# Encoder layer with pooling, gated and convolution branches, projection and normalisation

A Trainium2 kernel in Tile, and a series of changes to it. Each change is traced through the code, then its result is given.

The kernel walks three blocks of 128-token tiles, and for each block it runs eight groups of input projections in `mm3`, which forms each float32 product from `hi` and `lo` halves with three TensorE matmuls accumulated in PSUM. Weights and activations pass through four `stage` slots, are split by ScalarE and VectorE, and sit in six-slot `whi` and `wlo` rings and in the `xhi` and `xlo` tiles. ScalarE, VectorE and GpSimd turn the projections into the pooling, gated and convolution branches, which `store` writes feature-major to the DRAM tiles `mixd`. The last part multiplies each stored tile by `w_out`, adds the scaled residual and normalises each row. Issue order comes from a modelled clock: `after` queues work on a heap, `poll` releases it between matmuls, and tracked dependencies between tiles supply the waits among the engines.

## The inputs

The reference program's inputs, by name, type and shape:

~~~text
x_prompt: float32 [1, 2048, 1024]
x_sample: float32 [8, 16, 1024]
state_pool: float32 [1, 8, 15, 256]
state_conv: float32 [1, 8, 30, 384]
w_in: float32 [1, 1024, 2816]
pool_w: float32 [1, 4, 64, 64]
pool_scale: float32 [1, 256]
gmlp_ln_g: float32 [1, 384]
gmlp_ln_b: float32 [1, 384]
gmlp_w: float32 [1, 4, 128, 128]
gmlp_b: float32 [1, 4, 128]
conv_w: float32 [1, 31, 384]
conv_b: float32 [1, 384]
conv_ln_g: float32 [1, 384]
conv_ln_b: float32 [1, 384]
conv_pw_w: float32 [1, 384, 384]
conv_pw_b: float32 [1, 384]
w_out: float32 [1, 1024, 1024]
b_out: float32 [1, 1024]
ln_g: float32 [1, 1024]
ln_b: float32 [1, 1024]
~~~

## The kernel

This version passes the check below.

~~~python
import heapq
from contextlib import ExitStack
import concourse.bass as bass
import concourse.tile as tile
from concourse import mybir
from concourse._compat import with_exitstack
from concourse.masks import make_identity
F32 = mybir.dt.float32
F32R = mybir.dt.float32r
AF = mybir.ActivationFunctionType
ALU = mybir.AluOpType
D = 1024
P = 128
KT = D // P
SEQ = 2048
NB, TS = 8, 16
NTILE = SEQ // P + 1
POOLC, CONVC = 15, 30
TAPS = 31
ALPHA = 2.0 ** 0.25
EPS = 1e-5
COL = {"a": 0, "ga": 256, "u": 512, "v": 896, "gb": 1280, "c1": 1664, "c2": 2048, "gc": 2432}
GROUPS = [
    [("c2", 0), ("c1", 0), ("c2", 1)],
    [("c1", 1), ("c2", 2), ("c1", 2)],
    [("ga", 0), ("a", 0)],
    [("ga", 1), ("a", 1)],
    [("v", 0), ("v", 1), ("v", 2)],
    [("gb", 0), ("gb", 1), ("gb", 2)],
    [("u", 0), ("u", 1), ("u", 2)],
    [("gc", 0), ("gc", 1), ("gc", 2)],
]
BLOCKS = [list(range(0, 6)), list(range(6, 12)), list(range(12, 17))]
TMAX = 768
RING, STAGE = 6, 4
TAILQ = 9
START = 6.0
WARM = 8
STEP = 3.9
CST = {}
_n = 0
for _name, _w in [("cb", 3), ("clg", 3), ("clb", 3), ("pwb", 3), ("psc", 2), ("bs", 4), ("bss", 4),
                  ("invw", 2), ("mask", 2), ("cnt", 32), ("cw", 3 * TAPS)]:
    CST[_name] = (_n, _n + _w)
    _n += _w
NCST = _n
def splits(total):
    tiles = total // P
    n = -(-tiles // 3)
    out, t = [], 0
    for i in range(n):
        w = -(-(tiles - t) // (n - i))
        out.append((t * P, w * P))
        t += w
    return out
@with_exitstack
def encoder_kernel(ctx: ExitStack, tc: tile.TileContext, a):
    nc = tc.nc
    PS = bass.MemoryType.PSUM
    const = ctx.enter_context(tc.tile_pool(name="const", bufs=1))
    core = ctx.enter_context(tc.tile_pool(name="core", bufs=1))
    psm = ctx.enter_context(tc.tile_pool(name="psm", bufs=6, space=PS))
    pst = ctx.enter_context(tc.tile_pool(name="pst", bufs=2, space=PS))
    dram = ctx.enter_context(tc.tile_pool(name="dram", bufs=1, space=bass.MemoryType.DRAM))
    ctx.enter_context(tc.manual_schedule())
    class Clock:
        pe = START
        dve = 0.0
        seq = 0
    events, fill = [], []
    def after(us, fn):
        Clock.seq += 1
        heapq.heappush(events, (Clock.pe + us, Clock.seq, fn))
    def run_fill():
        while fill and Clock.dve < Clock.pe - 0:
            fill.pop(0)[1]()
    def drain(tag=None):
        while fill and (tag is None or any(t == tag for t, _ in fill)):
            fill.pop(0)[1]()
    def poll(us):
        Clock.pe += us
        while events and events[0][0] <= Clock.pe:
            heapq.heappop(events)[2]()
        run_fill()
    def flush():
        while events:
            heapq.heappop(events)[2]()
    class Vector:
        def __getattr__(self, name):
            fn = getattr(nc.vector, name)
            def call(*args, **kw):
                size = kw["in_"] if name.startswith("bn") else kw["out"] if "out" in kw else args[0]
                n = 1
                for d in size.shape[1:]:
                    n *= d
                over = 0.13 if name == "scalar_tensor_tensor" else 0.07
                Clock.dve += over + 1.05 * n / (1920 if name == "tensor_scalar" else 960)
                return fn(*args, **kw)
            return call
    vec = Vector()
    warm = const.tile([P, 1], F32, name="warm")
    nc.vector.memset(warm, 0.0)
    nc.scalar.activation(out=warm, in_=warm, func=AF.Silu)
    mhalf = const.tile([P, 1], F32, name="mhalf")
    nc.gpsimd.memset(mhalf, -0.5)
    onec = const.tile([P, 1], F32, name="onec")
    nc.gpsimd.memset(onec, 1.0)
    eps = const.tile([P, 1], F32, name="eps")
    nc.gpsimd.memset(eps, EPS)
    ring = {}
    def split(hi, lo, src, then=None):
        nc.scalar.copy(hi, src)
        def low():
            vec.tensor_tensor(out=lo, in0=src, in1=hi.bitcast(F32), op=ALU.subtract)
            if then is not None:
                then()
        if ring.get("ready"):
            after(1.0, low)
        else:
            low()
    def stage():
        return core.tile([P, TMAX], F32, tag="stage", bufs=STAGE, name="stage")
    class Piece:
        def __init__(self, key, src, cols):
            self.key, self.n, self.cols = key, src.shape[1], cols
            self.st = stage()[:, :self.n * cols].rearrange("p (k c) -> p k c", k=self.n)
            nc.sync.dma_start(out=self.st, in_=src)
        def split(self, then=None):
            hi = core.tile([P, 2, 384], F32R, tag="whi", bufs=RING, name="whi")
            lo = core.tile([P, 2, 384], F32R, tag="wlo", bufs=RING, name="wlo")
            split(hi[:, :self.n, :self.cols], lo[:, :self.n, :self.cols], self.st, then)
            ring.setdefault(self.key, []).append((hi, lo))
    def wslice(key, k, c0, n):
        hi, lo = ring[key][k // 2]
        return hi[:, k % 2, c0:c0 + n], lo[:, k % 2, c0:c0 + n]
    def mm3(outs, kdim=KT, hook=None):
        for k in range(kdim):
            for ps, lhs, rhs in outs:
                lh, ll = lhs(k)
                rh, rl = rhs(k)
                nc.tensor.matmul(ps, lh, rh, start=(k == 0), stop=False)
                nc.tensor.matmul(ps, lh, rl, start=False, stop=False)
                nc.tensor.matmul(ps, ll, rh, start=False, stop=(k == kdim - 1))
            if hook is not None:
                hook(k)
            poll(sum(3 * (o[0].shape[-1] / 2400 + 0.0025) for o in outs))
        Clock.dve = max(Clock.dve, Clock.pe)
    gofs = []
    o = 0
    for g in GROUPS:
        gofs.append(o)
        o += len(g) * P * KT
    def w_in(key, g):
        w = len(GROUPS[g]) * P
        v = a["w_in"][:, gofs[g]:gofs[g] + KT * w].rearrange("p (k c) -> p k c", k=KT)
        return [lambda k0=k0: Piece(key, v[:, k0:k0 + 2, :], w) for k0 in range(0, KT, 2)]
    xhi = [None] * (KT // 2)
    xlo = [None] * (KT // 2)
    class XRow:
        def __init__(self, b, k, mid=None):
            self.k, self.T = k, len(BLOCKS[b]) * P
            t0 = BLOCKS[b][0] * P
            self.st = stage()[:, :self.T]
            src = a["xT"][k * P:(k + 1) * P, t0:t0 + self.T]
            if mid is None:
                nc.sync.dma_start(out=self.st, in_=src)
            else:
                nc.sync.dma_start(out=self.st[:, :384], in_=src[:, :384])
                mid()
                nc.sync.dma_start(out=self.st[:, 384:], in_=src[:, 384:])
        def split(self, then=None, halves=False):
            kp, h = divmod(self.k, 2)
            if h == 0:
                xhi[kp] = core.tile([P, 2, TMAX], F32R, tag=f"xhi{kp}", name=f"xhi{kp}")
                xlo[kp] = core.tile([P, 2, TMAX], F32R, tag=f"xlo{kp}", name=f"xlo{kp}")
            for t in (slice(0, 384), slice(384, self.T)) if halves else (slice(0, self.T),):
                split(xhi[kp][:, h, t], xlo[kp][:, h, t], self.st[:, t], then)
    def xslice(k, t0, n):
        return xhi[k // 2][:, k % 2, t0:t0 + n], xlo[k // 2][:, k % 2, t0:t0 + n]
    wz = const.tile([P, 512], mybir.dt.bfloat16, name="wz")
    nc.gpsimd.memset(wz, 0.0)
    wps = pst.tile([P, 512], F32, tag="tr", name="wps")
    for _ in range(WARM):
        nc.tensor.matmul(wps, wz[:, 0:P], wz, start=True, stop=True)
    wg = w_in((0, 0), 0)
    wv = a["w_in"][:, 0:KT * 384].rearrange("p (k c) -> p k c", k=KT)
    w0 = stage().rearrange("p (k c) -> p k c", k=2)
    whi0 = core.tile([P, 2, 384], F32R, tag="whi", bufs=RING, name="whi")
    wlo0 = core.tile([P, 2, 384], F32R, tag="wlo", bufs=RING, name="wlo")
    ring[0, 0] = [(whi0, wlo0)]
    rows = []
    for k in range(2):
        rows.append(XRow(0, k, lambda k=k: nc.sync.dma_start(out=w0[:, k, :], in_=wv[:, k, :])))
    w1 = wg[1]()
    for k in range(2):
        nc.vector.tensor_copy(whi0[:, k, :], w0[:, k, :])
        nc.vector.tensor_tensor(out=wlo0[:, k, :], in0=w0[:, k, :], in1=whi0[:, k, :].bitcast(F32),
                                op=ALU.subtract)
        rows[k].split(halves=True)
    w1.split()
    for k in range(2, KT, 2):
        rows = [XRow(0, k), XRow(0, k + 1)]
        if k < 6:
            w1 = wg[k // 2 + 1]()
        for r in rows:
            r.split()
        if k < 6:
            w1.split()
    cst = const.tile([P, NCST], F32, name="cst")
    nc.sync.dma_start(out=cst, in_=a["cst"])
    def C(name, j=0, n=1):
        return cst[:, CST[name][0] + j:CST[name][0] + j + n]
    ident = const.tile([P, P], F32, name="ident")
    make_identity(nc, ident)
    ones = const.tile([P, P], F32R, name="ones")
    nc.scalar.activation(out=ones, in_=ident, func=AF.Identity, scale=0.0, bias=onec)
    onef = ones.bitcast(F32)
    cw = const.tile([P, 3 * TAPS], F32, name="cw")
    nc.vector.tensor_scalar_mul(cw, C("cw", 0, 3 * TAPS), 0.5)
    cp = ctx.enter_context(tc.tile_pool(name="convp", bufs=1))
    tmp_cm = tc.tile_pool(name="tmp", bufs=1, reuse_waits="tile")
    tmp = tmp_cm.__enter__()
    vg = tmp.tile([P, 384], F32, name="vg")
    vb = tmp.tile([P, 384], F32, name="vb")
    wss = tmp.tile([P, 4, P], F32, name="wss_c")
    wst = [tmp.tile([P, 4, P], F32R, name=f"wst{x}") for x in ("hi", "lo")]
    pw = [tmp.tile([P, 2, P], F32R, name=f"poolw{x}") for x in ("hi", "lo")]
    nc.gpsimd.memset(wss, 0.0)
    def load_v():
        nc.sync.dma_start(out=vg, in_=a["gmlp_ln_g"].partition_broadcast(P))
        nc.sync.dma_start(out=vb, in_=a["gmlp_ln_b"].partition_broadcast(P))
        w = raw("wst0", 4)
        nc.sync.dma_start(out=w, in_=a["gw"])
        after(10, lambda: keep_lower(w))
        after(14, lambda: split(*wst, w))
    def raw(name, n):
        return tmp.tile([P, TMAX // P, 384], F32, tag="wide", name=name).rearrange(
            "p a b -> p (a b)")[:, :n * P].rearrange("p (n t) -> p n t", t=P)
    def load_pool():
        w = raw("pw0", 2)
        nc.gpsimd.memset(w, 0.0)
        for j in range(2):
            for h in range(2):
                r = slice(h * 64, h * 64 + 64)
                nc.sync.dma_start(out=w[r, j, r], in_=a["pool_w"][2 * j + h])
        after(8, lambda: split(*pw, w))
    def load_small():
        for i in range(NB):
            r = slice(i * TS, (i + 1) * TS)
            nc.sync.dma_start(out=wss[r, :, r], in_=a["gw"][0:TS, :, 0:TS])
    def keep_lower(w):
        nc.gpsimd.affine_select(out=w, in_=w, compare_op=ALU.is_ge, fill=0.0, base=0,
                                pattern=[[0, 4], [1, P]], channel_multiplier=-1)
    after(12, load_pool)
    after(24, load_v)
    after(130, load_small)
    after(145, lambda: keep_lower(wss))
    mixd = [dram.tile([P, D], F32, name=f"mix{i}") for i in range(NTILE)]
    stored = {}
    def store(q, j, src):
        nc.sync.dma_start(out=mixd[q][:, j * P:j * P + src.shape[1]], in_=src)
        stored[q] = stored.get(q, 0) + src.shape[1]
    halo_a = const.tile([P, 2, POOLC], F32, name="halo_a")
    halo_c = const.tile([P, 3, CONVC], F32, name="halo_c")
    nc.gpsimd.memset(halo_a, 0.0)
    nc.gpsimd.memset(halo_c, 0.0)
    exts = cp.tile([P, 3, NB, CONVC + TS], F32, name="cexts")
    aexts = tmp.tile([P, 2, NB, POOLC + TS], F32, name="aexts")
    def load_states():
        for j in range(3):
            nc.sync.dma_start(out=exts[:, j, :, 0:CONVC], in_=a["state_conv"][j * P:(j + 1) * P])
        for j in range(2):
            nc.sync.dma_start(out=aexts[:, j, :, 0:POOLC], in_=a["state_pool"][j * P:(j + 1) * P])
    def double_states():
        nc.gpsimd.tensor_scalar(exts[:, :, :, 0:CONVC], exts[:, :, :, 0:CONVC], 2.0, 0.0,
                                op0=ALU.mult, op1=ALU.add)
    after(240, load_states)
    after(255, double_states)
    def stats(src, npiece, nm, then):
        st = const.tile([P, npiece, 6], F32, tag=f"st{npiece}", bufs=4, name=nm + "st")
        for i in range(npiece):
            vec.bn_stats(out=st[:, i, :], in_=src(i))
        mv = const.tile([P, 2], F32, tag="mv", bufs=4, name=nm + "mv")
        vec.bn_aggr(out=mv, in_=st.rearrange("p a b -> p (a b)"))
        def rest():
            r = rstd(mv, nm)
            after(1.2, lambda: then(*r))
        after(1.0, rest)
    def rstd(mv, nm):
        rs = const.tile([P, 1], F32, tag="rs", bufs=4, name=nm + "rs")
        nc.gpsimd.tensor_scalar(rs, mv[:, 1:2], 1.0, EPS, op0=ALU.mult, op1=ALU.add)
        nc.gpsimd.tensor_tensor(out=rs, in0=rs, in1=mhalf, op=ALU.pow)
        nm_ = const.tile([P, 1], F32, tag="nm", bufs=4, name=nm + "nm")
        nc.gpsimd.tensor_scalar(nm_, mv[:, 0:1], rs, -1.0, op0=ALU.mult, op1=ALU.mult)
        return rs, nm_
    def normalise(out, src, rs, nm_):
        nc.scalar.activation(out=out, in_=src, func=AF.Identity, scale=rs, bias=nm_)
    pwhi = const.tile([P, 3, 384], F32R, name="pwhi")
    pwlo = const.tile([P, 3, 384], F32R, name="pwlo")
    def load_pw():
        st = [stage()[:, :384] for _ in range(3)]
        for k in range(3):
            nc.sync.dma_start(out=st[k], in_=a["conv_pw_w"][k * P:(k + 1) * P, :])
        for k in range(3):
            split(pwhi[:, k, :], pwlo[:, k, :], st[k])
    conv_state = {}
    def prompt_width(b):
        return min(len(BLOCKS[b]), SEQ // P - BLOCKS[b][0]) * P
    def c_in(b, todo, wkey, hook=None):
        T, Tp = len(BLOCKS[b]) * P, prompt_width(b)
        runs, pss = [], {}
        for what, j, c0 in todo:
            if what == "c2":
                drain(j)
                ext = cp.tile([P, CONVC + TMAX], F32, tag=f"cext{j}", name=f"cext{j}")
                conv_state[(b, "ext", j)] = ext
                nc.gpsimd.tensor_copy(ext[:, 0:CONVC], halo_c[:, j, :])
            for t0, n in splits(T):
                ps = psm.tile([P, 512], F32, tag="mm", name="ps_c")
                pss[(what, j, t0)] = ps
                runs.append((ps[:, :n], lambda k, c0=c0: wslice(wkey, k, c0, P),
                             lambda k, t0=t0, n=n: xslice(k, t0, n)))
        if len(todo) > 1:
            mm3(runs)
        for what, j, c0 in todo:
            ext = conv_state[(b, "ext", j)]
            for t0, n in splits(T):
                if len(todo) == 1:
                    mm3([runs.pop(0)], hook=hook if t0 > 0 else None)
                ps = pss[(what, j, t0)]
                m = max(min(n, Tp - t0), 0)
                pieces = []
                if m > 0:
                    pieces.append((ext[:, CONVC + t0:CONVC + t0 + m], ps[:, :m]))
                if m < n:
                    pieces.append((exts[:, j, :, CONVC:], ps[:, m:n].rearrange("p (b t) -> p b t", b=NB)))
                for e, p in pieces:
                    if what == "c2":
                        nc.scalar.activation(out=e, in_=p, func=AF.Tanh, scale=0.5)
                    else:
                        vec.scalar_tensor_tensor(out=e, in0=e, scalar=1.0, in1=p,
                                                       op0=ALU.add, op1=ALU.mult)
            if what == "c1":
                nc.gpsimd.tensor_copy(halo_c[:, j, :], ext[:, Tp:Tp + CONVC])
                if conv_state.get("held") is None:
                    conv(b, j)
                else:
                    conv_state["held"].append(lambda j=j: conv(b, j))
    def conv(b, j):
        T, Tp = len(BLOCKS[b]) * P, prompt_width(b)
        ext = conv_state[(b, "ext", j)]
        acc = cp.tile([P, TMAX], F32, tag=f"acc{j}", name=f"acc{j}")
        conv_state[(b, "acc", j)] = acc
        parts = [(acc[:, 0:Tp], lambda k: ext[:, k:k + Tp])]
        if T > Tp:
            parts.append((acc[:, Tp:T].rearrange("p (b t) -> p b t", b=NB),
                          lambda k: exts[:, j, :, k:k + TS]))
        def tap(k, out, src):
            w = cw[:, j * TAPS + k:j * TAPS + k + 1]
            if k == 0:
                vec.tensor_scalar(out, src(k), w, C("cb", j), op0=ALU.mult, op1=ALU.add)
            else:
                vec.scalar_tensor_tensor(out=out, in0=src(k), scalar=w, in1=out, op0=ALU.mult, op1=ALU.add)
        for k in range(TAPS):
            for out, src in parts:
                fill.append((j, lambda k=k, out=out, src=src: tap(k, out, src)))
        if T > Tp:
            def states():
                ns = cp.tile([P, 384], F32, tag="s", bufs=2, name="ncs")[:, :(1 + NB) * CONVC]
                ns = ns.rearrange("p (i t) -> p i t", t=CONVC)
                nc.scalar.mul(ns[:, 0, :], ext[:, Tp:Tp + CONVC], 0.5)
                nc.scalar.mul(ns[:, 1:, :], exts[:, j, :, TS:TS + CONVC], 0.5)
                nc.sync.dma_start(out=a["o_conv_p"][j * P:(j + 1) * P], in_=ns[:, 0, :])
                nc.sync.dma_start(out=a["o_conv_s"][j * P:(j + 1) * P], in_=ns[:, 1:, :])
            after(90, states)
    def c_gate(b, todo, wkey, hook=None):
        T = len(BLOCKS[b]) * P
        runs = []
        for j, c0 in todo:
            if j == 0:
                conv_state[(b, "sg")] = cp.tile([P, 3, TMAX], F32, tag="sgc", name="sgc")
            for t0, n in splits(T):
                ps = psm.tile([P, 512], F32, tag="mm", name="ps_gc")
                runs.append((ps[:, :n], lambda k, c0=c0: wslice(wkey, k, c0, P),
                             lambda k, t0=t0, n=n: xslice(k, t0, n)))
        if len(todo) > 1:
            mm3(runs, hook=hook)
        sg = conv_state[(b, "sg")]
        for j, c0 in todo:
            for t0, n in splits(T):
                r = runs.pop(0)
                if len(todo) == 1:
                    mm3([r], hook=hook if t0 > 0 else None)
                nc.scalar.activation(out=sg[:, j, t0:t0 + n], in_=r[0], func=AF.Silu)
    def tail_steps(b):
        st = {}
        def add3(x, y, name):
            s = cp.tile([P, 384], F32, tag="s", bufs=2, name=name)[:, :x.shape[1]]
            vec.tensor_tensor(out=s, in0=x, in1=y[0], op=ALU.add)
            vec.tensor_tensor(out=s, in0=s, in1=y[1], op=ALU.add)
            return s
        def sums(i, t0, n):
            x = [conv_state[(b, "acc", j)][:, t0:t0 + n] for j in range(3)]
            x = add3(x[0], x[1:], "csum")
            hi = cp.tile([P, 384], F32R, tag=f"shi{i}", name="shi")[:, :n]
            lo = cp.tile([P, 384], F32R, tag=f"slo{i}", name="slo")[:, :n]
            split(hi, lo, x)
            st["sum", i] = (hi, lo)
        def centre(i, t0, n):
            ps = pst.tile([P, 384], F32, tag="tr", name="ps_mean")[:, :n]
            for x, first in zip(st["sum", i], (True, False)):
                nc.tensor.matmul(ps, ones, x, start=first, stop=not first)
            def go():
                sq = cp.tile([P, 3, 384], F32, tag="mixs", name="csq")
                for j in range(3):
                    vec.scalar_tensor_tensor(out=d[:, j, t0:t0 + n], in0=ps, scalar=-1.0 / 384,
                                             in1=conv_state[(b, "acc", j)][:, t0:t0 + n],
                                             op0=ALU.mult, op1=ALU.add)
                    nc.scalar.activation(out=sq[:, j, :n], in_=d[:, j, t0:t0 + n], func=AF.Square)
                def total():
                    st["sq", i] = add3(sq[:, 0, :n], [sq[:, j, :n] for j in (1, 2)], "csqs")
                after(1.0, total)
            after(0.4, go)
        def variance(i, t0, n):
            ps = pst.tile([P, 384], F32, tag="tr", name="ps_var")
            nt = n // P
            def one(t):
                nc.tensor.matmul(ps[:, t:t + 1], st["sq", i][:, t * P:(t + 1) * P], onef[:, 0:1],
                                 start=True, stop=True)
                if t + 1 < nt:
                    after(0.2, lambda: one(t + 1))
                else:
                    after(0.4, go)
            v = const.tile([P, 3], F32, tag="cvar", bufs=2, name="cvar")[:, :nt]
            rb = cp.tile([P, 384], F32, tag="s", bufs=2, name="crs").rearrange("p (i t) -> p i t", t=P)
            st["rs", i] = rb
            def go():
                nc.scalar.activation(out=v, in_=ps[:, :nt], func=AF.Identity, scale=1.0 / 384, bias=eps)
                nc.gpsimd.tensor_tensor(out=v, in0=v, in1=mhalf.to_broadcast([P, nt]), op=ALU.pow)
                after(1.2, wide)
            def wide():
                for t in range(nt):
                    nc.scalar.activation(out=rb[:, t, :], in_=onef, func=AF.Identity, scale=v[:, t:t + 1])
            one(0)
        def scale(i, t0, n):
            ps = pst.tile([P, 384], F32, tag="tr", name="ps_rstd")
            for t in range(n // P):
                nc.tensor.transpose(ps[:, t * P:(t + 1) * P], st["rs", i][:, t, :], ident)
            def go():
                for j in range(3):
                    vec.tensor_tensor(out=d[:, j, t0:t0 + n], in0=d[:, j, t0:t0 + n], in1=ps[:, :n], op=ALU.mult)
            after(0.4, go)
        def gate(t0, n, j):
            s = cp.tile([P, 384], F32, tag="s", bufs=2, name="s")
            hi = cp.tile([P, 384], F32R, tag=f"shi{j}", name="shi")
            lo = cp.tile([P, 384], F32R, tag=f"slo{j}", name="slo")
            nc.scalar.activation(out=s[:, :n], in_=d[:, j, t0:t0 + n], func=AF.Silu,
                                 scale=C("clg", j), bias=C("clb", j))
            split(hi[:, :n], lo[:, :n], s[:, :n])
            st["s", t0, j] = (hi, lo)
        def pointwise(t0, n, j):
            nt = n // P
            if j == 0:
                st["m", t0] = cp.tile([P, 3, 3, P], F32, tag="mixs", bufs=1, name="mixs")
            m = st["m", t0]
            sg = conv_state[(b, "sg")]
            ps = psm.tile([P, 512], F32, tag="mm", name="ps_pw")
            mm3([(ps[:, :n], lambda k: (pwhi[:, k, j * P:(j + 1) * P], pwlo[:, k, j * P:(j + 1) * P]),
                  lambda k: (st["s", t0, k][0][:, :n], st["s", t0, k][1][:, :n]))], 3)
            vec.scalar_tensor_tensor(
                out=m[:, :nt, j, :], scalar=C("pwb", j), op0=ALU.add, op1=ALU.mult,
                in0=ps[:, :n].rearrange("p (i t) -> p i t", t=P),
                in1=sg[:, j, t0:t0 + n].rearrange("p (i t) -> p i t", t=P))
            if j == 2:
                for i in range(nt):
                    after(2, lambda i=i: store(BLOCKS[b][t0 // P + i], 5, m[:, i].rearrange("p j t -> p (j t)")))
        todo = splits(len(BLOCKS[b]) * P)
        d = cp.tile([P, 3, TMAX], F32, tag="dc", name="dc")
        for step in (sums, centre):
            for i, (t0, n) in enumerate(todo):
                yield lambda: step(i, t0, n)
        held, conv_state["held"] = conv_state["held"], None
        for fn in held:
            fn()
        for i, (t0, n) in enumerate(todo):
            yield lambda: variance(i, t0, n)
            yield None
            yield lambda: scale(i, t0, n)
        for t0, n in todo:
            for j in range(3):
                yield lambda: gate(t0, n, j)
            for j in range(3):
                yield lambda: pointwise(t0, n, j)
    def spread(steps, every=STEP):
        def go():
            try:
                fn = next(steps)
            except StopIteration:
                return
            if fn is not None:
                fn()
            after(every, go)
        go()
    b_state = {}
    def b_v(b, wkey, hook=None):
        tiles = BLOCKS[b]
        zb = tmp.tile([P, TMAX // P, 384], F32, tag="wide", name="zb")
        b_state[b] = zb
        i = 0
        while i < len(tiles):
            run = [q for q in tiles[i:i + 3] if q < NTILE - 1] or [tiles[i]]
            sample = run[0] == NTILE - 1
            if len(run) > 1:
                vn = tmp.tile([P, 3, 384], F32, tag="vn", bufs=2, name="vn")
            else:
                vn = tmp.tile([P, 384], F32, tag="yb", bufs=2, name="vn1").rearrange("p (r c) -> p r c", r=1)
            for r, q in enumerate(run):
                ps = psm.tile([P, 512], F32, tag="mm", name="ps_v")
                t0 = (i + r) * P
                mm3([(ps[:, :384], lambda k: xslice(k, t0, P), lambda k: wslice(wkey, k, 0, 384))],
                    hook=hook if i + r == len(tiles) - 1 else None)
                def norm(rs, nm_, o=vn[:, r, :], ps=ps):
                    normalise(o, ps[:, :384], rs, nm_)
                    def gain():
                        nc.gpsimd.tensor_tensor(out=o, in0=o, in1=vg, op=ALU.mult)
                        nc.gpsimd.tensor_tensor(out=o, in0=o, in1=vb, op=ALU.add)
                    after(0.8, gain)
                stats(lambda _: ps[:, :384], 1, "v", norm)
            if sample:
                after(7, lambda vn=vn: nc.sync.dma_start(out=a["o_v"], in_=vn[:, 0, :]))
            def mix(h, i=i, n=len(run), vn=vn, sample=sample):
                c = slice(h * 96, (h + 1) * 96)
                if n == 3:
                    v = [tmp.tile([P, 384], F32R, tag=x, bufs=2, name=x)[:, :n * 96]
                         .rearrange("p (r c) -> p r c", c=96) for x in ("vhi", "vlo")]
                    split(*v, vn[:, :, c])
                    terms = [(wst[0], v[0]), (wst[0], v[1]), (wst[1], v[0])]
                else:
                    ws = [wss] if sample else [w.bitcast(F32) for w in wst]
                    terms = [(w, vn[:, :n, c]) for w in ws]
                def product():
                    ps = psm.tile([P, 512], F32, tag="mm", name="ps_z")
                    pv = ps[:, :n * 96].rearrange("p (r c) -> p r c", c=96)
                    for w, x in terms:
                        nc.tensor.matmul(pv, w[:, h, :], x, start=w is terms[0][0] and x is terms[0][1],
                                         stop=w is terms[-1][0] and x is terms[-1][1])
                    nc.scalar.activation(out=zb[:, i:i + n, h * 96:(h + 1) * 96], in_=pv, func=AF.Identity,
                                         bias=C("bss" if sample else "bs", h), scale=1.0)
                after(4, product)
            for h in range(4):
                after(8 + 1.5 * h, lambda h=h, mix=mix: mix(h))
            i += len(run)
    def b_gate(b, wkey, hook=None):
        zb = b_state[b]
        for i in range(len(BLOCKS[b])):
            ps = psm.tile([P, 512], F32, tag="mm", name="ps_gb")
            mm3([(ps[:, :384], lambda k: xslice(k, i * P, P), lambda k: wslice(wkey, k, 0, 384))],
                hook=hook if i == len(BLOCKS[b]) - 1 else None)
            sg = tmp.tile([P, 384], F32, tag="sg", bufs=4, name="sgb")
            nc.scalar.activation(out=sg, in_=ps[:, :384], func=AF.Silu)
            after(11, lambda i=i, sg=sg: nc.gpsimd.tensor_tensor(out=zb[:, i, :], in0=zb[:, i, :], in1=sg,
                                                                op=ALU.mult))
    def b_u(b, wkey, hook=None):
        zb = b_state[b]
        for i, q in enumerate(BLOCKS[b]):
            ps = psm.tile([P, 512], F32, tag="mm", name="ps_u")
            mm3([(ps[:, :384], lambda k: xslice(k, i * P, P), lambda k: wslice(wkey, k, 0, 384))],
                hook=hook if i == len(BLOCKS[b]) - 1 else None)
            def out(ps=ps, i=i, q=q):
                yb = tmp.tile([P, 384], F32, tag="yb", bufs=2, name="yb")
                vec.tensor_tensor(out=yb, in0=ps[:, :384], in1=zb[:, i, :], op=ALU.mult)
                def turn():
                    tp = pst.tile([P, 384], F32, tag="tr", name="tp_b")
                    for j in range(3):
                        nc.tensor.transpose(tp[:, j * P:(j + 1) * P], yb[:, j * P:(j + 1) * P], ident)
                    st = tmp.tile([P, 384], F32, tag="yt", bufs=2, name="yt")
                    after(0.4, lambda: nc.scalar.copy(st, tp))
                    after(2.4, lambda: store(q, 2, st))
                after(3, turn)
            if i < 3:
                after(4, out)
            else:
                out()
    a_state = {}
    def a_gate(b, j, wkey, c0, hook=None):
        T = len(BLOCKS[b]) * P
        sg = tmp.tile([P, TMAX], F32, tag="sga", bufs=2, name="sga")
        a_state[j] = sg
        for t0, n in splits(T):
            ps = psm.tile([P, 512], F32, tag="mm", name="ps_ga")
            mm3([(ps[:, :n], lambda k: wslice(wkey, k, c0, P), lambda k: xslice(k, t0, n))],
                hook=hook if t0 > 0 else None)
            nc.scalar.activation(out=sg[:, t0:t0 + n], in_=ps[:, :n], func=AF.Silu)
    def a_main(b, j, wkey, c0, hook=None):
        T, Tp = len(BLOCKS[b]) * P, prompt_width(b)
        ext = tmp.tile([P, 1152], F32, tag="vn", bufs=2, name="aext")[:, :POOLC + TMAX]
        nc.gpsimd.tensor_copy(ext[:, 0:POOLC], halo_a[:, j, :])
        for t0, n in splits(T):
            ps = psm.tile([P, 512], F32, tag="mm", name="ps_a")
            mm3([(ps[:, :n], lambda k: wslice(wkey, k, c0, P), lambda k: xslice(k, t0, n))],
                hook=hook if t0 > 0 else None)
            m = max(min(n, Tp - t0), 0)
            if m > 0:
                nc.scalar.copy(ext[:, POOLC + t0:POOLC + t0 + m], ps[:, :m])
            if m < n:
                nc.scalar.copy(aexts[:, j, :, POOLC:], ps[:, m:n].rearrange("p (b t) -> p b t", b=NB))
        nc.gpsimd.tensor_copy(halo_a[:, j, :], ext[:, Tp:Tp + POOLC])
        d = tmp.tile([P, 1152], F32, tag="vn", bufs=2, name="dpool")
        def windows(x, s1, s2, out, L, first):
            cur, w, bufs_ = x, 1, [s1, s2]
            for step in range(1 if j == 0 else 3):
                lo = 2 * w - 1
                dst = bufs_[step % 2]
                vec.tensor_tensor(out=dst(lo, L), in0=cur(lo, L), in1=cur(lo - w, L - w), op=ALU.add)
                cur, w = dst, 2 * w
            dst = s2 if cur is s1 else s1
            vec.scalar_tensor_tensor(out=dst(POOLC, L), in0=cur(POOLC - w, L - w), scalar=C("mask", j),
                                           in1=cur(POOLC, L), op0=ALU.mult, op1=ALU.add)
            if first:
                vec.tensor_tensor(out=dst(POOLC, POOLC + 16), in0=dst(POOLC, POOLC + 16),
                                        in1=C("cnt", 16 * j, 16), op=ALU.mult)
            vec.scalar_tensor_tensor(out=out, in0=dst(POOLC, L), scalar=C("invw", j), in1=x(POOLC, L),
                                           op0=ALU.mult, op1=ALU.subtract)
        wide = tmp.tile([P, TMAX // P, 384], F32, tag="wide", name="s12").rearrange("p a b -> p (a b)")
        s1, s2 = wide[:, 0:POOLC + TMAX], wide[:, POOLC + TMAX:2 * (POOLC + TMAX)]
        windows(lambda p, q: ext[:, p:q], lambda p, q: s1[:, p:q], lambda p, q: s2[:, p:q],
                d[:, 0:Tp], POOLC + Tp, b == 0)
        if T > Tp:
            r1, r2 = (tmp.tile([P, 384], F32, tag="sg", bufs=4, name=nm)[:, :NB * (POOLC + TS)]
                      .rearrange("p (b t) -> p b t", b=NB) for nm in ("r1", "r2"))
            windows(lambda p, q: aexts[:, j, :, p:q], lambda p, q: r1[:, :, p:q], lambda p, q: r2[:, :, p:q],
                    d[:, Tp:T].rearrange("p (b t) -> p b t", b=NB), POOLC + TS, False)
            def states():
                nc.sync.dma_start(out=a["o_pool_p"][j * P:(j + 1) * P], in_=ext[:, Tp:Tp + POOLC])
                nc.sync.dma_start(out=a["o_pool_s"][j * P:(j + 1) * P], in_=aexts[:, j, :, TS:TS + POOLC])
            after(4, states)
        sg = a_state[j]
        st = {}
        def halve(t0, n):
            st["d", t0] = [tmp.tile([P, 384], F32R, tag=x, bufs=2, name=x)[:, :n] for x in ("vhi", "vlo")]
            split(*st["d", t0], d[:, t0:t0 + n])
        def mix(t0, n):
            ps = psm.tile([P, 512], F32, tag="mm", name="ps_pool")
            hi, lo = st["d", t0]
            nc.tensor.matmul(ps[:, :n], pw[0][:, j, :], hi, start=True, stop=False)
            nc.tensor.matmul(ps[:, :n], pw[0][:, j, :], lo, start=False, stop=False)
            nc.tensor.matmul(ps[:, :n], pw[1][:, j, :], hi, start=False, stop=True)
            y = tmp.tile([P, 384], F32, tag="yt", bufs=2, name="ya")
            vec.scalar_tensor_tensor(out=y[:, :n], in0=ps[:, :n], scalar=C("psc", j),
                                           in1=sg[:, t0:t0 + n], op0=ALU.mult, op1=ALU.mult)
            for i in range(n // P):
                after(2, lambda i=i: store(BLOCKS[b][t0 // P + i], j, y[:, i * P:(i + 1) * P]))
        for i, (t0, n) in enumerate(splits(T)):
            after(7 + 2 * i, lambda t0=t0, n=n: halve(t0, n))
            after(13.5 + 2 * i, lambda t0=t0, n=n: mix(t0, n))
    class Loader:
        def __init__(self, jobs):
            self.jobs, self.out, self.used = list(jobs), [], 0
            self.start()
        def start(self):
            while self.jobs and self.used + self.jobs[0][1] <= STAGE:
                fn, w = self.jobs.pop(0)
                self.used += w
                self.out.append((fn(), w))
        def next(self, n=1):
            for _ in range(n):
                if self.out:
                    job, w = self.out.pop(0)
                    job.split(lambda w=w: self.free(w))
        def free(self, w):
            self.used -= w
            self.start()
        def hook(self, plan):
            return lambda k: self.next(plan.get(k, 0))
    LASTB, LASTG = len(BLOCKS) - 1, len(GROUPS) - 1
    def group_work(b, g, hook):
        key, group = (b, g), GROUPS[g]
        what = group[0][0]
        if what in ("v", "gb", "u"):
            {"v": b_v, "gb": b_gate, "u": b_u}[what](b, key, hook)
        elif what in ("c1", "c2"):
            todo = [(w, j, c * P) for c, (w, j) in enumerate(group)]
            if g == 0:
                c_in(b, todo[:2], key)
                todo = todo[2:]
            for i, t in enumerate(todo):
                c_in(b, [t], key, hook if i == len(todo) - 1 else None)
        elif g == LASTG:
            c_gate(b, [(0, 0)], key)
            c_gate(b, [(1, P), (2, 2 * P)], key, hook)
        else:
            for c, (what, j) in enumerate(group):
                {"ga": a_gate, "a": a_main}[what](b, j, key, c * P, hook if c == len(group) - 1 else None)
    ring["ready"] = True
    after(60, load_pw)
    for b in range(len(BLOCKS)):
        if b > 0:
            drain()
            conv_state["held"] = []
            spread(tail_steps(b - 1))
        for g in range(LASTG):
            loads = Loader([(fn, 1) for fn in w_in((b, g + 1), g + 1)])
            after(6, loads.next)
            after(9, loads.next)
            group_work(b, g, loads.hook({1: 1, 3: 1}))
        if b < LASTB:
            W = [(fn, 1) for fn in w_in((b + 1, 0), 0)]
            X = [(lambda k=k: XRow(b + 1, k), 1) for k in range(KT)]
            loads = Loader(W[:2] + X[:1] + W[2:3] + X[1:3] + W[3:] + X[3:])
            group_work(b, LASTG, loads.hook({1: 1, 2: 1, 3: 2, 4: 2, 5: 2, 6: 2}))
            loads.next(3)
            X = None
    flush()
    tmp_cm.__exit__(None, None, None)
    op = ctx.enter_context(tc.tile_pool(name="outp", bufs=1, reuse_waits="tile"))
    ahead = {}
    class Mixed:
        def __init__(self, q):
            assert stored[q] == D
            self.q = q
            self.st = [(c0, n, stage()[:, :n]) for c0, n in ((0, TMAX), (TMAX, D - TMAX))]
            for c0, n, st in self.st:
                nc.sync.dma_start(out=st, in_=mixd[q][:, c0:c0 + n])
        def split(self, then=None):
            mhi = op.tile([P, KT, P], F32R, tag="mhi", bufs=3, name="mhi")
            mlo = op.tile([P, KT, P], F32R, tag="mlo", bufs=3, name="mlo")
            for c0, n, st in self.st:
                split(mhi.rearrange("p k t -> p (k t)")[:, c0:c0 + n],
                      mlo.rearrange("p k t -> p (k t)")[:, c0:c0 + n], st, then if c0 > 0 else None)
            ahead[self.q] = (mhi, mlo)
    wv = a["w_out"].rearrange("(k p) c -> p k c", p=P)
    wo = []
    class WPart:
        def __init__(self, kp, part):
            self.kp, self.part = kp, part
            self.st, n = stage(), 0
            for h, c0, c1 in (((0, 0, TMAX),), ((0, TMAX, D), (1, 0, 512)), ((1, 512, D),))[part]:
                nc.sync.dma_start(out=self.st[:, n:n + c1 - c0], in_=wv[:, 2 * kp + h, c0:c1])
                n += c1 - c0
            self.n = n
        def split(self, then=None):
            kp, part, n = self.kp, self.part, self.n
            if part == 0:
                wo.append([core.tile([P, 2, TMAX], F32R, tag=f"{x}{kp}", name=f"wo{x}{kp}")
                           .rearrange("p k c -> p (k c)") for x in ("xhi", "xlo")])
            if part < 2:
                hi, lo = (w[:, part * TMAX:part * TMAX + n] for w in wo[kp])
            else:
                hi, lo = (core.tile([P, 2, 384], F32R, tag=x, bufs=RING, name=x)
                          .rearrange("p k c -> p (k c)")[:, :n] for x in ("whi", "wlo"))
                wo[kp] += [hi, lo]
            split(hi, lo, self.st[:, :n], then)
    jobs = [(lambda q=q: Mixed(q), 2) for q in range(3)]
    jobs += [(lambda kp=kp, part=part: WPart(kp, part), 1) for kp in range(KT // 2) for part in range(3)]
    loads = Loader(jobs)
    group_work(LASTB, LASTG, loads.hook({1: 2, 2: 1, 3: 2, 4: 1, 5: 2, 6: 1}))
    while loads.out:
        loads.next()
        flush()
    bc = {}
    for nm in ("b_out", "ln_g", "ln_b"):
        bc[nm] = op.tile([P, D], F32, name=nm)
        nc.sync.dma_start(out=bc[nm], in_=a[nm].partition_broadcast(P))
    nc.gpsimd.tensor_scalar(bc["b_out"], bc["b_out"], 1.0 / ALPHA, 0.0, op0=ALU.mult, op1=ALU.add)
    def wout(k, c0, n):
        kp, h = divmod(k, 2)
        if h == 0 or c0 < 512:
            o = h * D + c0
            return wo[kp][0][:, o:o + n], wo[kp][1][:, o:o + n]
        return wo[kp][2][:, c0 - 512:c0 - 512 + n], wo[kp][3][:, c0 - 512:c0 - 512 + n]
    def cols(q):
        return ((0, 512), (512, 512)) if q < NTILE - 1 else ((0, 512), (512, 256), (768, 256))
    resid = {}
    last = const.tile([P, KT, 6], F32, name="last")
    def load_resid(q):
        xr = op.tile([P, D], F32, tag="xr", bufs=5, name="xr")
        nc.sync.dma_start(out=xr, in_=a["x_prompt"][q * P:(q + 1) * P, :] if q < NTILE - 1 else a["x_sample"])
        resid[q] = xr
    def add_bias(q):
        nc.gpsimd.tensor_tensor(out=resid[q], in0=resid[q], in1=bc["b_out"], op=ALU.add)
    def out_runs(q):
        mhi, mlo = ahead.pop(q)
        runs = []
        for c0, n in cols(q):
            ps = psm.tile([P, 512], F32, tag="mm", name="ps_o")
            runs.append((ps[:, :n], lambda k: (mhi[:, k, :], mlo[:, k, :]), lambda k, c0=c0, n=n: wout(k, c0, n)))
        return runs
    def out_finish(q, runs, together):
        y = resid[q]
        for (c0, n), r in zip(cols(q), runs):
            if not together:
                mm3([r])
            vec.scalar_tensor_tensor(out=y[:, c0:c0 + n], in0=y[:, c0:c0 + n], scalar=ALPHA,
                                     in1=r[0], op0=ALU.mult, op1=ALU.add)
            if q == NTILE - 1:
                for i in range(c0 // P, (c0 + n) // P):
                    vec.bn_stats(out=last[:, i, :], in_=y[:, i * P:(i + 1) * P])
        dst = a["o_y"][q * P:(q + 1) * P, :] if q < NTILE - 1 else a["o_ys"]
        if q < NTILE - 1:
            def norm(rs, nm_):
                normalise(y, y, rs, nm_)
                after({0: 6, 1: 15}.get(q, 1.2), gain)
            def gain():
                vec.tensor_tensor(out=y, in0=y, in1=bc["ln_g"], op=ALU.mult)
                vec.tensor_tensor(out=y, in0=y, in1=bc["ln_b"], op=ALU.add)
                after(2.5, lambda: nc.sync.dma_start(out=dst, in_=y))
            after(0.2, lambda: stats(lambda i: y[:, i * 512:(i + 1) * 512], 2, "o", norm))
        else:
            mv = const.tile([P, 2], F32, name="lmv")
            vec.bn_aggr(out=mv, in_=last.rearrange("p a b -> p (a b)"))
            rs, nm_ = rstd(mv, "l")
            c2 = slice(896, D)
            normalise(y[:, c2], y[:, c2], rs, nm_)
            nc.gpsimd.tensor_tensor(out=y[:, c2], in0=y[:, c2], in1=bc["ln_g"][:, c2], op=ALU.mult)
            nc.gpsimd.tensor_tensor(out=y[:, c2], in0=y[:, c2], in1=bc["ln_b"][:, c2], op=ALU.add)
            halves = (slice(0, 448), slice(448, 896))
            for c in halves:
                vec.scalar_tensor_tensor(out=y[:, c], in0=y[:, c], scalar=mv[:, 0:1], in1=bc["ln_g"][:, c],
                                         op0=ALU.subtract, op1=ALU.mult)
            for c in halves:
                vec.scalar_tensor_tensor(out=y[:, c], in0=y[:, c], scalar=rs, in1=bc["ln_b"][:, c],
                                         op0=ALU.mult, op1=ALU.add)
                nc.sync.dma_start(out=dst[:, c], in_=y[:, c])
            nc.sync.dma_start(out=dst[:, c2], in_=y[:, c2])
    for q in range(5):
        load_resid(q)
    for q in range(3):
        add_bias(q)
    both = [out_runs(q) for q in range(2)]
    mm3([r for t in both for r in t])
    for q in range(2):
        out_finish(q, both[q], True)
    tail = tail_steps(LASTB)
    nxt = Mixed(3)
    for q in range(2, NTILE):
        if tail is not None and (not fill or q == TAILQ):
            drain()
            conv_state["held"] = []
            after(6, lambda tail=tail: spread(tail, 4.4))
            tail = None
        if q + 1 < NTILE:
            after(3, nxt.split)
            nxt = Mixed(q + 2) if q + 2 < NTILE else None
            after(3, lambda q=q: add_bias(q + 1))
        if 5 <= q + 2 < NTILE:
            after(5 if q == 3 else 1, lambda q=q: load_resid(q + 2))
        out_finish(q, out_runs(q), False)
    flush()
_OUTS = {
    "o_y": (SEQ, D), "o_ys": (P, D), "o_pool_p": (256, POOLC), "o_conv_p": (384, CONVC),
    "o_pool_s": (256, NB, POOLC), "o_conv_s": (384, NB, CONVC), "o_v": (P, 384),
}
def kernel(**inputs):
    import numpy as np
    import concourse.bacc as bacc
    from concourse.bass_utils import run_bass_kernel_spmd
    x = {k: np.asarray(v) for k, v in inputs.items()}
    f32 = np.float32
    xs = x["x_sample"].reshape(P, D)
    win = x["w_in"][0]
    parts = []
    for g in GROUPS:
        cols = np.concatenate([win[:, COL[n] + j * P:COL[n] + (j + 1) * P] for n, j in g], axis=1)
        parts.append(cols.reshape(KT, P, -1).transpose(1, 0, 2).reshape(P, -1))
    cst = np.zeros((P, NCST), f32)
    def put(name, arr):
        cst[:, CST[name][0]:CST[name][1]] = arr
    for name, key, n in (("cb", "conv_b", 3), ("clg", "conv_ln_g", 3), ("clb", "conv_ln_b", 3),
                         ("pwb", "conv_pw_b", 3), ("psc", "pool_scale", 2)):
        put(name, x[key][0].reshape(n, P).T)
    put("bs", x["gmlp_b"][0].T)
    put("bss", np.concatenate([x["gmlp_b"][0][:, :TS].T] * NB, axis=0))
    put("cw", x["conv_w"][0].T.reshape(3, P, TAPS).transpose(1, 0, 2).reshape(P, 3 * TAPS))
    win_of = [[2, 4], [8, 16]]
    for j in range(2):
        for h in range(2):
            r, w = slice(64 * h, 64 * h + 64), win_of[j][h]
            cst[r, CST["invw"][0] + j] = 1.0 / w
            cst[r, CST["mask"][0] + j] = float(h)
            for t in range(16):
                cst[r, CST["cnt"][0] + 16 * j + t] = w / min(w, t + 1)
    arrays = {
        "xT": np.concatenate([x["x_prompt"][0].T, xs.T], axis=1),
        "x_prompt": x["x_prompt"][0], "x_sample": xs,
        "w_in": np.concatenate(parts, axis=1), "w_out": x["w_out"][0],
        "cst": cst, "gw": x["gmlp_w"][0].transpose(2, 0, 1), "pool_w": x["pool_w"][0],
        "conv_pw_w": x["conv_pw_w"][0],
        "state_pool": x["state_pool"][0].transpose(2, 0, 1),
        "state_conv": x["state_conv"][0].transpose(2, 0, 1),
        "gmlp_ln_g": x["gmlp_ln_g"][0], "gmlp_ln_b": x["gmlp_ln_b"][0],
        "b_out": x["b_out"][0], "ln_g": x["ln_g"][0], "ln_b": x["ln_b"][0],
    }
    arrays = {f"in_{k}": np.ascontiguousarray(v) for k, v in arrays.items()}
    nc = bacc.Bacc("TRN2", target_bir_lowering=False, num_devices=1, dynamic_dma_scratch_size=1024)
    aps = {}
    for k, v in arrays.items():
        aps[k[3:]] = nc.dram_tensor(k, v.shape, mybir.dt.from_np(v.dtype), kind="ExternalInput").ap()
    for k, s in _OUTS.items():
        aps[k] = nc.dram_tensor(k, s, F32, kind="ExternalOutput").ap()
    with tile.TileContext(nc) as tc:
        encoder_kernel(tc, aps)
    got = run_bass_kernel_spmd(nc, [arrays], core_ids=[0]).results[0]
    return (
        got["o_y"].reshape(1, SEQ, D),
        got["o_ys"].reshape(NB, TS, D),
        np.ascontiguousarray(got["o_pool_p"].T).reshape(1, 1, POOLC, 256),
        np.ascontiguousarray(got["o_conv_p"].T).reshape(1, 1, CONVC, 384),
        np.ascontiguousarray(got["o_pool_s"].transpose(1, 2, 0))[None],
        np.ascontiguousarray(got["o_conv_s"].transpose(1, 2, 0))[None],
        got["o_v"].reshape(1, NB, TS, 384),
    )
~~~

## The check

Each version is built for the chip and then run in the instruction-level simulator with its race detector on. The run must end, and the outputs must be finite and agree with the reference within bounds. A version can fail by a data race (a PSUM bank conflict among them), a semaphore race, a deadlock, NaN or inf, wrong values, a read of memory that it has not written, or a refusal by the build. The simulator fills memory that was never written with NaN and refuses most reads of bytes that still belong to an earlier tile. Tile gives a tile its slot at its first write; tiles of one tag take their slots in the order in which the code first writes them, while other ready work may be reordered; a deadlock over slots is found when the kernel is built.

## Change 1, to the kernel above

This one passes the check and is taken as given; a later change starts from it.

~~~diff
--- before.py
+++ after.py
@@ -133,7 +133,7 @@
     def wslice(key, k, c0, n):
         hi, lo = ring[key][k // 2]
         return hi[:, k % 2, c0:c0 + n], lo[:, k % 2, c0:c0 + n]
-    def mm3(outs, kdim=KT, hook=None):
+    def mm3(outs, kdim=KT, hook=None, seeded=False):
         for k in range(kdim):
             for ps, lhs, rhs in outs:
                 lh, ll = lhs(k)
~~~

## Change 2, to the kernel above

This one passes the check and is taken as given; a later change starts from it.

~~~diff
--- before.py
+++ after.py
@@ -121,8 +121,8 @@
     def stage():
         return core.tile([P, TMAX], F32, tag="stage", bufs=STAGE, name="stage")
     class Piece:
-        def __init__(self, key, src, cols):
-            self.key, self.n, self.cols = key, src.shape[1], cols
+        def __init__(self, key, src, cols, keep=None):
+            self.key, self.n, self.cols, self.keep = key, src.shape[1], cols, keep
             self.st = stage()[:, :self.n * cols].rearrange("p (k c) -> p k c", k=self.n)
             nc.sync.dma_start(out=self.st, in_=src)
         def split(self, then=None):
~~~

## Change 3, on top of change 1

~~~diff
--- before.py
+++ after.py
@@ -59,8 +59,9 @@
     PS = bass.MemoryType.PSUM
     const = ctx.enter_context(tc.tile_pool(name="const", bufs=1))
     core = ctx.enter_context(tc.tile_pool(name="core", bufs=1))
-    psm = ctx.enter_context(tc.tile_pool(name="psm", bufs=6, space=PS))
     pst = ctx.enter_context(tc.tile_pool(name="pst", bufs=2, space=PS))
+    psm_cm = tc.tile_pool(name="psm", bufs=6, space=PS)
+    psm = psm_cm.__enter__()
     dram = ctx.enter_context(tc.tile_pool(name="dram", bufs=1, space=bass.MemoryType.DRAM))
     ctx.enter_context(tc.manual_schedule())
     class Clock:
@@ -138,9 +139,9 @@
             for ps, lhs, rhs in outs:
                 lh, ll = lhs(k)
                 rh, rl = rhs(k)
-                nc.tensor.matmul(ps, lh, rh, start=(k == 0), stop=False)
-                nc.tensor.matmul(ps, lh, rl, start=False, stop=False)
-                nc.tensor.matmul(ps, ll, rh, start=False, stop=(k == kdim - 1))
+                nc.tensor.matmul(ps, lh, rh, start=(k == 0 and not seeded), stop=False, skip_group_check=seeded)
+                nc.tensor.matmul(ps, lh, rl, start=False, stop=False, skip_group_check=seeded)
+                nc.tensor.matmul(ps, ll, rh, start=False, stop=(k == kdim - 1), skip_group_check=seeded)
             if hook is not None:
                 hook(k)
             poll(sum(3 * (o[0].shape[-1] / 2400 + 0.0025) for o in outs))
@@ -757,6 +758,10 @@
     while loads.out:
         loads.next()
         flush()
+    psm_cm.__exit__(None, None, None)
+    pso = ctx.enter_context(tc.tile_pool(name="pso", bufs=1, space=PS, reuse_waits="tile"))
+    psm = ctx.enter_context(tc.tile_pool(name="psm2", bufs=2, space=PS, reuse_waits="tile"))
+    banks = [pso.tile([P, 512], F32, name=f"ps_o{i}") for i in range(4)]
     bc = {}
     for nm in ("b_out", "ln_g", "ln_b"):
         bc[nm] = op.tile([P, D], F32, name=nm)
@@ -771,53 +776,67 @@
     def cols(q):
         return ((0, 512), (512, 512)) if q < NTILE - 1 else ((0, 512), (512, 256), (768, 256))
     resid = {}
-    last = const.tile([P, KT, 6], F32, name="last")
+    last = const.tile([P, 3, 6], F32, name="last")
     def load_resid(q):
         xr = op.tile([P, D], F32, tag="xr", bufs=5, name="xr")
         nc.sync.dma_start(out=xr, in_=a["x_prompt"][q * P:(q + 1) * P, :] if q < NTILE - 1 else a["x_sample"])
         resid[q] = xr
     def add_bias(q):
         nc.gpsimd.tensor_tensor(out=resid[q], in0=resid[q], in1=bc["b_out"], op=ALU.add)
+    FIRST = 3
+    bank, seeds = [0], {}
+    def seed(q):
+        runs = []
+        for c0, n in cols(q):
+            if q == 2:
+                ps = psm.tile([P, 512], F32, tag="mm", name="ps_o")
+            else:
+                ps = banks[bank[0] % 4]
+                bank[0] += 1
+            if q >= FIRST:
+                nc.scalar.activation(out=ps[:, :n], in_=resid[q][:, c0:c0 + n], func=AF.Identity, scale=ALPHA)
+            runs.append(ps[:, :n])
+        seeds[q] = runs
     def out_runs(q):
         mhi, mlo = ahead.pop(q)
-        runs = []
-        for c0, n in cols(q):
-            ps = psm.tile([P, 512], F32, tag="mm", name="ps_o")
-            runs.append((ps[:, :n], lambda k: (mhi[:, k, :], mlo[:, k, :]), lambda k, c0=c0, n=n: wout(k, c0, n)))
-        return runs
+        return [(ps, lambda k: (mhi[:, k, :], mlo[:, k, :]), lambda k, c0=c0, n=n: wout(k, c0, n))
+                for ps, (c0, n) in zip(seeds[q], cols(q))]
     def out_finish(q, runs, together):
         y = resid[q]
-        for (c0, n), r in zip(cols(q), runs):
+        ps = seeds.pop(q)
+        for i, (c0, n) in enumerate(cols(q)):
             if not together:
-                mm3([r])
-            vec.scalar_tensor_tensor(out=y[:, c0:c0 + n], in0=y[:, c0:c0 + n], scalar=ALPHA,
-                                     in1=r[0], op0=ALU.mult, op1=ALU.add)
+                mm3([runs[i]], seeded=q >= FIRST)
+            if q < FIRST:
+                vec.scalar_tensor_tensor(out=y[:, c0:c0 + n], in0=y[:, c0:c0 + n], scalar=ALPHA,
+                                         in1=ps[i], op0=ALU.mult, op1=ALU.add)
+                ps[i] = y[:, c0:c0 + n]
             if q == NTILE - 1:
-                for i in range(c0 // P, (c0 + n) // P):
-                    vec.bn_stats(out=last[:, i, :], in_=y[:, i * P:(i + 1) * P])
+                vec.bn_stats(out=last[:, i, :], in_=ps[i])
         dst = a["o_y"][q * P:(q + 1) * P, :] if q < NTILE - 1 else a["o_ys"]
         if q < NTILE - 1:
             def norm(rs, nm_):
-                normalise(y, y, rs, nm_)
+                for (c0, n), p in zip(cols(q), ps):
+                    normalise(y[:, c0:c0 + n], p, rs, nm_)
                 after({0: 6, 1: 15}.get(q, 1.2), gain)
             def gain():
                 vec.tensor_tensor(out=y, in0=y, in1=bc["ln_g"], op=ALU.mult)
                 vec.tensor_tensor(out=y, in0=y, in1=bc["ln_b"], op=ALU.add)
                 after(2.5, lambda: nc.sync.dma_start(out=dst, in_=y))
-            after(0.2, lambda: stats(lambda i: y[:, i * 512:(i + 1) * 512], 2, "o", norm))
+            after(0.2, lambda: stats(lambda i: ps[i], 2, "o", norm))
         else:
             mv = const.tile([P, 2], F32, name="lmv")
             vec.bn_aggr(out=mv, in_=last.rearrange("p a b -> p (a b)"))
             rs, nm_ = rstd(mv, "l")
-            c2 = slice(896, D)
-            normalise(y[:, c2], y[:, c2], rs, nm_)
+            c2 = slice(768, D)
+            normalise(y[:, c2], ps[2], rs, nm_)
             nc.gpsimd.tensor_tensor(out=y[:, c2], in0=y[:, c2], in1=bc["ln_g"][:, c2], op=ALU.mult)
             nc.gpsimd.tensor_tensor(out=y[:, c2], in0=y[:, c2], in1=bc["ln_b"][:, c2], op=ALU.add)
-            halves = (slice(0, 448), slice(448, 896))
-            for c in halves:
-                vec.scalar_tensor_tensor(out=y[:, c], in0=y[:, c], scalar=mv[:, 0:1], in1=bc["ln_g"][:, c],
+            parts = (slice(0, 512), slice(512, 768))
+            for c, p in zip(parts, ps):
+                vec.scalar_tensor_tensor(out=y[:, c], in0=p, scalar=mv[:, 0:1], in1=bc["ln_g"][:, c],
                                          op0=ALU.subtract, op1=ALU.mult)
-            for c in halves:
+            for c in parts:
                 vec.scalar_tensor_tensor(out=y[:, c], in0=y[:, c], scalar=rs, in1=bc["ln_b"][:, c],
                                          op0=ALU.mult, op1=ALU.add)
                 nc.sync.dma_start(out=dst[:, c], in_=y[:, c])
@@ -826,6 +845,8 @@
         load_resid(q)
     for q in range(3):
         add_bias(q)
+    for q in range(3):
+        seed(q)
     both = [out_runs(q) for q in range(2)]
     mm3([r for t in both for r in t])
     for q in range(2):
@@ -844,6 +865,8 @@
             after(3, lambda q=q: add_bias(q + 1))
         if 5 <= q + 2 < NTILE:
             after(5 if q == 3 else 1, lambda q=q: load_resid(q + 2))
+        if q + 1 < NTILE:
+            after(7, lambda q=q: seed(q + 1))
         out_finish(q, out_runs(q), False)
     flush()
 _OUTS = {
~~~

The change has ScalarE write the scaled residual into fixed PSUM banks, on which the output matmuls accumulate from the fourth row tile on. Two things are to be checked: whether `stats` and `normalise` have issued their last reads of each entry of `banks` before `seed` rewrites it, and whether the `has_written` bits are set on every column that a seeded matmul adds to.

`seed` deals the four tiles out by `banks[bank[0] % 4]`; only `q` = 2 takes a `psm` tile. Tiles 0 and 1 use four counts and tiles 3 to 15 use 26, so `seed(16)` begins at count 30. `cols(16)` has three entries, which take banks 2, 3 and 0, and bank 0 holds columns 0 to 511 of `q` = 15.

In loop `q` = 15 `after(7, lambda q=q: seed(q + 1))` is queued before `out_finish`, whose two `mm3` calls each poll eight times at 0.6475 µs. Time 7 passes at the third poll of the second call. Bank 0 is summed but unread, since `stats` is queued after both calls and `normalise` follows it. ScalarE writes tile 16's scaled residual over columns 0 to 255, and output rows 1920 to 2047 are built from that.

Tiles 0 and 1 run with `start` true at `k` = 0 over all 512 columns of each bank. The Trainium skill's PSUM page says ScalarE writes leave `has_written` alone, so seeded matmuls do add.

Verdict: it gives wrong values.

Result: the version gave wrong values.

~~~text
output 0 (1, 2048, 1024): relative error 1.413e-01 (under 2e-2 is asked for); farthest at (0, 2002, 139): -2.487152338027954 for 11.649959564208984
output 1 (8, 16, 1024): relative error 7.987e-07 (under 2e-2 is asked for); farthest at (3, 3, 591): 6.240739822387695 for 6.240752220153809
output 2 (1, 1, 15, 256): relative error 4.315e-07 (under 2e-2 is asked for); farthest at (0, 0, 6, 236): -2.343097686767578 for -2.343095541000366
output 3 (1, 1, 30, 384): relative error 4.674e-07 (under 2e-2 is asked for); farthest at (0, 0, 6, 128): -1.8956682682037354 for -1.8956700563430786
output 4 (1, 8, 15, 256): relative error 4.334e-07 (under 2e-2 is asked for); farthest at (0, 3, 1, 78): -3.2778987884521484 for -3.27789568901062
[cut]
~~~

## Change 4, on top of change 2

This one passes the check and is taken as given; a later change starts from it.

~~~diff
--- before.py
+++ after.py
@@ -130,6 +130,20 @@
             lo = core.tile([P, 2, 384], F32R, tag="wlo", bufs=RING, name="wlo")
             split(hi[:, :self.n, :self.cols], lo[:, :self.n, :self.cols], self.st, then)
             ring.setdefault(self.key, []).append((hi, lo))
+            if self.keep is not None:
+                after(3, lambda: put(self.keep, hi, lo, self.cols))
+    def put(keep, hi, lo, cols):
+        for x, part in enumerate((hi, lo)):
+            nc.sync.dma_start(out=keep[:, x], in_=part[:, :, :cols].bitcast(F32))
+    class Kept:
+        def __init__(self, key, k, keep, cols, staged):
+            if staged:
+                parts = [stage().bitcast(F32R).rearrange("p (k c) -> p k c", k=2) for _ in range(2)]
+            else:
+                parts = [core.tile([P, 2, 384], F32R, tag=x, bufs=RING, name=x) for x in ("whi", "wlo")]
+            for x, part in enumerate(parts):
+                nc.sync.dma_start(out=part[:, :, :cols].bitcast(F32), in_=keep[:, x])
+            ring.setdefault(key, [None] * (KT // 2))[k] = tuple(parts)
     def wslice(key, k, c0, n):
         hi, lo = ring[key][k // 2]
         return hi[:, k % 2, c0:c0 + n], lo[:, k % 2, c0:c0 + n]
~~~

## Change 5, on top of change 4

~~~diff
--- before.py
+++ after.py
@@ -167,7 +167,17 @@
     def w_in(key, g):
         w = len(GROUPS[g]) * P
         v = a["w_in"][:, gofs[g]:gofs[g] + KT * w].rearrange("p (k c) -> p k c", k=KT)
-        return [lambda k0=k0: Piece(key, v[:, k0:k0 + 2, :], w) for k0 in range(0, KT, 2)]
+        if key[0] == 0:
+            kept[g] = [dram.tile([P, 2, 2, w], F32, name=f"keep{g}_{k0}") for k0 in range(0, KT, 2)]
+        keep = kept[g] if key[0] == 0 else [None] * (KT // 2)
+        return [lambda k0=k0: Piece(key, v[:, k0:k0 + 2, :], w, keep[k0 // 2]) for k0 in range(0, KT, 2)]
+    kept = {}
+    def w_kept(b, g):
+        w = len(GROUPS[g]) * P
+        return [lambda k=k: Kept((b, g), k, kept[g][k], w, g % 2 == 1 and k < 2) for k in range(KT // 2)]
+    def put_first():
+        hi, lo = ring[0, 0][0]
+        put(kept[0][0], hi, lo, 384)
     xhi = [None] * (KT // 2)
     xlo = [None] * (KT // 2)
     class XRow:
@@ -265,6 +275,7 @@
     def keep_lower(w):
         nc.gpsimd.affine_select(out=w, in_=w, compare_op=ALU.is_ge, fill=0.0, base=0,
                                 pattern=[[0, 4], [1, P]], channel_multiplier=-1)
+    after(5, put_first)
     after(12, load_pool)
     after(24, load_v)
     after(130, load_small)
~~~

The change allocates DRAM tiles for the first block's weights and has `put` and `put_first` copy each split `hi` and `lo` pair there. Two things are to be checked: whether each `whi` and `wlo` tile keeps its slot until `put` has issued its read, and whether both tiles of a pair are fully written in program order before `put` or `put_first` reads them.

A group fills four `whi` and four `wlo` tiles, and each tag has `RING` = 6 slots, so a slot is written again six tiles later. From group 1 on, pieces 0 and 1 are split 6 and 9 µs into the preceding group, pieces 2 and 3 at `k` = 1 and 3 of its last product. Pieces 0 and 1 therefore pass their slots to pieces 2 and 3 of the next group, and pieces 2 and 3 to pieces 0 and 1 two groups on, at least 15 µs later. `put` is due 3 µs after the split. Group 0's pieces are split before any poll; `whi0` gives way only after the first `mm3`, 8 × 1.95 = 15.6 µs, and `put_first` is due at 5. Each read is issued before the slot's next write, which waits for it.

`Piece.split` issues the whole `hi` copy at once. `low` writes `lo` at once, or 1.0 µs later when `ring` has `"ready"`; `after(3, ...)` is called at the same `Clock.pe`, and the heap releases the earlier time first. Both rows of `whi0` and `wlo0` are written on `nc.vector` before any poll. `put` reads only `[:, :, :cols]`, so every byte has been written.

Verdict: it passes the check.

Result: the version passed the check.

## Change 6, to the kernel above

~~~diff
--- before.py
+++ after.py
@@ -836,7 +836,7 @@
         if tail is not None and (not fill or q == TAILQ):
             drain()
             conv_state["held"] = []
-            after(6, lambda tail=tail: spread(tail, 4.4))
+            after(10, lambda tail=tail: spread(tail, 4.1))
             tail = None
         if q + 1 < NTILE:
             after(3, nxt.split)
@@ -862,6 +862,9 @@
     for g in GROUPS:
         cols = np.concatenate([win[:, COL[n] + j * P:COL[n] + (j + 1) * P] for n, j in g], axis=1)
         parts.append(cols.reshape(KT, P, -1).transpose(1, 0, 2).reshape(P, -1))
+    wout = x["w_out"][0]
+    wout = np.concatenate([wout[:256], wout[640:],
+                           wout[256:640].reshape(4, 3, 32, D).transpose(1, 0, 2, 3).reshape(384, D)])
     cst = np.zeros((P, NCST), f32)
     def put(name, arr):
         cst[:, CST[name][0]:CST[name][1]] = arr
@@ -882,7 +885,7 @@
     arrays = {
         "xT": np.concatenate([x["x_prompt"][0].T, xs.T], axis=1),
         "x_prompt": x["x_prompt"][0], "x_sample": xs,
-        "w_in": np.concatenate(parts, axis=1), "w_out": x["w_out"][0],
+        "w_in": np.concatenate(parts, axis=1), "w_out": wout,
         "cst": cst, "gw": x["gmlp_w"][0].transpose(2, 0, 1), "pool_w": x["pool_w"][0],
         "conv_pw_w": x["conv_pw_w"][0],
         "state_pool": x["state_pool"][0].transpose(2, 0, 1),
~~~

The change starts the last block's tail steps later at a shorter interval, and reorders the rows of `w_out` on the host. Two things are to be checked: whether the column order in which `store` fills `mixd` matches the row order of the new `wout`, and whether the tail's stores bring `stored[q]` to `D` before each `Mixed(q)` of the last block is built.

`store(q, 2, st)` in `b_u` puts the gated branch in columns 256 to 639 of `mixd`, chunks 2 to 4; `pointwise` puts the convolution branch at chunk 5, columns 640 to 1023. `Mixed` keeps that order, and the kernel's `wout(k, c0, n)` pairs chunk `k` with the `k`-th 128 rows. The host array now has `wout[640:]`, the convolution rows, at 256 to 639 and the gated rows behind them. Chunks 2 to 7 of every token meet the other branch's weights, in `o_y` and `o_ys` alike. `transpose(1, 0, 2, 3)` also permutes the gated rows, but the swap has already mispaired them.

A tail wait of 4.1 or 4.4 takes seven polls of 0.6475 µs, 16 polls to a loop. Counted from the starting loop, step 15 (numbered from 0) and its stores end at poll 125; with 6 and 4.4 they end at 119. `Mixed(12)` is built in loop 10, so the assertion in the kernel above needs a start in loop 2, 128 polls ahead, and 125 fits. Tiles 15 and 16 are stored by poll 167, before `Mixed(15)` at 176. The projection itself is wrong.

Verdict: it gives wrong values.

Result: the version gave wrong values.

~~~text
output 0 (1, 2048, 1024): relative error 1.101e+00 (under 2e-2 is asked for); farthest at (0, 1815, 143): -12.085609436035156 for 4.925450801849365
output 1 (8, 16, 1024): relative error 1.094e+00 (under 2e-2 is asked for); farthest at (4, 9, 857): -5.152676582336426 for 9.33406925201416
output 2 (1, 1, 15, 256): relative error 4.315e-07 (under 2e-2 is asked for); farthest at (0, 0, 6, 236): -2.343097686767578 for -2.343095541000366
output 3 (1, 1, 30, 384): relative error 4.674e-07 (under 2e-2 is asked for); farthest at (0, 0, 6, 128): -1.8956682682037354 for -1.8956700563430786
output 4 (1, 8, 15, 256): relative error 4.334e-07 (under 2e-2 is asked for); farthest at (0, 3, 1, 78): -3.2778987884521484 for -3.27789568901062
[cut]
~~~
